# A change to a kernel

A Trainium2 kernel in Tile. Each change is traced through the code before it is run; then its result is given, and at the end why.

## The inputs

From the reference program:

~~~python
D_MODEL = 1024
BATCH = 1
SEQ = 256
DEPTH = 2
GRID_W = 64
CTX_LEN = 256
MIX_WIDTH = D_MODEL
N_BRANCH = 3
HEAD_DIM = 128
ATT_HEADS = MIX_WIDTH // HEAD_DIM
ATT_KV_HEADS = ATT_HEADS // 4
ATT_WIDTH = ATT_HEADS * HEAD_DIM
KV_WIDTH = ATT_KV_HEADS * HEAD_DIM
Q_BLOCK = 128
ROPE_THETA = 10000.0
HG_KDIM = 128
HG_HEADS = MIX_WIDTH // HG_KDIM
HG_VDIM = MIX_WIDTH // HG_HEADS
HG_KWIDTH = HG_HEADS * HG_KDIM
HG_VWIDTH = HG_HEADS * HG_VDIM
HG_CHUNK = 64
HG_MIN_F = 1e-6
HY_WIDTH = MIX_WIDTH
HY_ORDER = 2
HY_SHORT = 3
HY_BANDS = 16
HY_EMB = 1 + 2 * HY_BANDS
HY_FILTER_HIDDEN = 64
HY_FAST_DECAY = 0.3
HY_SLOW_DECAY = 1.5
HY_TARGET = 1e-2
HY_MIN_DECAY = math.log(HY_TARGET) / HY_SLOW_DECAY
HY_MAX_DECAY = math.log(HY_TARGET) / HY_FAST_DECAY
D_FF = 4 * D_MODEL
EPS = 1e-6
F32 = jnp.float32
IN_TOTAL = (ATT_WIDTH + 2 * KV_WIDTH + 3 * HG_KWIDTH + 2 * HG_VWIDTH
            + (HY_ORDER + 1) * HY_WIDTH + N_BRANCH * D_MODEL)
_first_inputs = setup_inputs
~~~

The reference program's inputs, by name, type and shape:

~~~text
x: float32 [1, 256, 1024]
c: float32 [1, 1024]
ctx: float32 [1, 256, 1024]
c_ctx: float32 [1024]
ada_w: float32 [2, 1024, 6144]
ada_b: float32 [2, 6144]
norm1_g: float32 [2, 1024]
norm2_g: float32 [2, 1024]
w_in: float32 [2, 1024, 12800]
q_norm_g: float32 [2, 128]
k_norm_g: float32 [2, 128]
hg_lb_raw: float32 [2, 2, 1024]
hg_norm_g: float32 [2, 128]
hy_short_w: float32 [2, 3, 3072]
hy_short_b: float32 [2, 3072]
hy_filt_w1: float32 [2, 33, 64]
hy_filt_b1: float32 [2, 64]
hy_filt_w2: float32 [2, 64, 64]
hy_filt_b2: float32 [2, 64]
hy_filt_w3: float32 [2, 64, 4096]
hy_freq: float32 [2, 2, 64]
hy_bias: float32 [2, 2, 1024]
w_branch: float32 [2, 3, 1024, 1024]
w_out: float32 [2, 1024, 1024]
w_mlp1: float32 [2, 1024, 4096]
w_mlp2: float32 [2, 4096, 1024]
~~~

## The kernel

This version passes the check below. Parts that the changes do not touch are left out, as marked.

~~~python
import heapq
import math
import re
from contextlib import ExitStack, contextmanager
from itertools import chain, islice
from types import SimpleNamespace
import numpy as np
import concourse.bass as bass
import concourse.tile as tile
from concourse import mybir
from concourse.masks import make_identity
F32 = mybir.dt.float32
F32R = mybir.dt.float32r
U8 = mybir.dt.uint8
BF16 = mybir.dt.bfloat16
AF = mybir.ActivationFunctionType
ALU = mybir.AluOpType
AX = mybir.AxisListType
P = 128
D = 1024
KT = D // P
NL = 256
NC = 256
NT = NL + NC
DEPTH = 2
HEADS = 8
EPS = 1e-6
MIN_F = 1e-6
ATT_SCALE = P ** -0.5
C_Q, C_K, C_V = 0, 1024, 1280
C_HQ, C_HF, C_HB, C_HI, C_HG = 1536, 2560, 3584, 4608, 5632
C_HY = 6656
C_GT = 9728
PAR = {}
# ... lines 35 to 39 left out
NPAR = _off
RING = 62
WBUF = 4
LOOK = 4
FIRST = 9
AHEAD = 2
MARGIN = 16
WINDOW = 400
GATE = 8
EARLY = 4
UPRIO = -1500.0
CAPS = {"ring": RING, "raw": WBUF, "whi": WBUF, "wlo": WBUF, "small": 32, "psum": 8}
class VT:
    __slots__ = ("name", "shape", "dt", "pool", "real", "slot", "left", "writer", "readers", "end", "live", "n")
    def __init__(self, name, shape, dt, pool):
        self.name, self.shape, self.dt, self.pool = name, tuple(shape), dt, pool
        self.real = self.slot = None
        self.left = 0
        self.writer, self.readers = None, []
        self.end = 0.0
        self.live = False
class View:
    __slots__ = ("vt", "path", "shape")
    def __init__(self, vt, path=(), shape=None):
        self.vt, self.path, self.shape = vt, path, tuple(shape if shape is not None else vt.shape)
    def __getitem__(self, idx):
        ix = idx if isinstance(idx, tuple) else (idx,)
        shp = []
        for i, n in enumerate(self.shape):
            if i >= len(ix):
                shp.append(n)
            elif isinstance(ix[i], slice):
                shp.append(len(range(*ix[i].indices(n))))
        return View(self.vt, self.path + (("getitem", idx),), shp)
    def rearrange(self, pat, **kw):
        l, r = (x.strip() for x in pat.split("->"))
        tok = lambda x: [g.strip("()").split() for g in re.findall(r"\([^)]*\)|\S+", x)]
        size = dict(kw)
        for g, n in zip(tok(l), self.shape):
            known = [size[a] for a in g if a in size]
            for a in g:
                if a not in size:
                    size[a] = n // int(np.prod(known)) if known else n
        return View(self.vt, self.path + (("rearrange", (pat, kw)),), [int(np.prod([size[a] for a in g])) for g in tok(r)])
    def unsqueeze(self, d):
        shp = list(self.shape)
        shp.insert(d, 1)
        return View(self.vt, self.path + (("unsqueeze", d),), shp)
    def to_broadcast(self, shape):
        return View(self.vt, self.path + (("to_broadcast", shape),), shape)
    def ap(self):
        a = self.vt.real
        for m, x in self.path:
            if m == "getitem":
                a = a[x]
            elif m == "rearrange":
                a = a.rearrange(x[0], **x[1])
            else:
                a = getattr(a, m)(x)
        return a
    def free(self):
        return int(np.prod(self.shape[1:]))
class Op:
    __slots__ = ("eng", "calls", "cost", "prio", "succ", "ndep", "ready", "allocs", "uses", "start", "fin", "seq", "lat")
ENGS = ("tensor", "vector", "scalar", "gpsimd", "sync")
PSUM_CAP = {"pd": 3, "pm": 6}
HELD_CAP = {"att": 2, "adaps": 1, "po": 2, "fsum": 1, "ss": 1}
class Plan:
    def __init__(self, tc):
        self.tc, self.nc = tc, tc.nc
        self.ops = []
        self.prio = 0.0
        self.dprio = None
        self.act_after = None
        self.gate = None
        self.wip = None
        self.group = None
        self.engines = {e: EngProxy(self, e) for e in ENGS}
# ... lines 118 to 198 left out
    def schedule(self, caps, margin, window):
        SEM = 200.0
# ... lines 201 to 203 left out
        wait = {e: [] for e in ENGS}
# ... lines 205 to 331 left out
    def issue(self, order, alloc):
        for o in order:
            for vt in o.allocs:
                if vt.real is None:
                    alloc(vt)
            eng = getattr(self.nc, o.eng)
            for m, a, kw in o.calls:
                res = lambda v: v.ap() if isinstance(v, View) else v
                getattr(eng, m)(*[res(v) for v in a], **{k: res(v) for k, v in kw.items()})
class EngProxy:
    def __init__(self, plan, eng):
        self.plan, self.eng = plan, eng
    def __getattr__(self, m):
        def call(*a, **kw):
            p = self.plan
            if p.group is not None:
                p.group.append((m, a, kw))
                return None
            return p.record(self.eng, [(m, a, kw)])
        return call
class Job:
    def __init__(self, src, rhs, n, evac, kind="fm", pre=None, fill=1.0):
        self.src, self.rhs, self.n, self.evac = src, rhs, n, evac
        self.kind, self.pre, self.fill = kind, pre, fill
        self.raw = self.hi = self.lo = None
class Kern:
    def __init__(self, tc, ins, out, es, dbg=None):
        self.tc, self.ins, self.out = tc, ins, out
# ... lines 360 to 367 left out
        mk = lambda name, **kw: es.enter_context(tc.tile_pool(name=name, bufs=1, **kw))
# ... lines 369 to 372 left out
    def nm(self, s):
        self.uid += 1
        return f"{s}_{self.uid}"
    def alloc(self, vt):
        if vt.pool in ("pd", "pm"):
            vt.real = self.psum.tile(list(vt.shape), vt.dt, tag=f"bank{vt.slot}", name=vt.name)
        else:
            vt.real = self.slots.tile(list(vt.shape), vt.dt, tag=f"{vt.pool}{vt.slot}", name=vt.name)
    def V(self, shape, s, dt, pool):
        return View(VT(self.nm(s), shape, dt, pool))
    def T(self, s="t", dt=F32):
        return self.V([P, 512], s, dt, "ring")
    def R(self, s="r"):
        return self.T(s, F32R)
    def PM(self, s="pm"):
        return self.V([P, 512], s, F32, "pm")
    def PD(self, s="pd"):
        return self.V([P, 512], s, F32, "pd")
    def S(self, shape, s="s", dt=F32):
        return self.V(shape, s, dt, "small")
    def fixed(self, real, shape, name, dt):
        vt = VT(name, shape, dt, "const")
        vt.real = real
        return View(vt)
    def C(self, shape, name, dt=F32):
        return self.fixed(self.cpool.tile(shape, dt, tag=name, name=name), shape, name, dt)
    def DR(self, shape, name):
        return self.fixed(self.dpool.tile(shape, F32, name=name), shape, name, F32)
    def mm3(self, ps, w, x, start, stop, skip=False):
        kw = {"skip_group_check": True} if skip else {}
        mm = self.nc.tensor.matmul
        outer, self.plan.group = self.plan.group, []
        mm(ps, lhsT=w[1], rhs=x[0], start=start, stop=False, **kw)
        mm(ps, lhsT=w[0], rhs=x[0], start=False, stop=False, **kw)
        mm(ps, lhsT=w[0], rhs=x[1], start=False, stop=stop, **kw)
        g, self.plan.group = self.plan.group, outer
        if outer is not None:
            outer += g
            return None
        return self.plan.record("tensor", g)
    @contextmanager
    def together(self):
        self.plan.group = []
        yield
        g, self.plan.group = self.plan.group, None
        self.plan.record("tensor", g)
    def mmt(self, ps, x, w, start, stop):
        mm = self.nc.tensor.matmul
        self.plan.group = []
        mm(ps, lhsT=x[0], rhs=w[0], start=start, stop=False, skip_group_check=True)
        mm(ps, lhsT=x[1], rhs=w[0], start=False, stop=False, skip_group_check=True)
        mm(ps, lhsT=x[0], rhs=w[1], start=False, stop=stop, skip_group_check=True)
        g, self.plan.group = self.plan.group, None
        return self.plan.record("tensor", g)
    def split(self, src, hi, lo, pool_lo=False, vec_hi=False):
        if vec_hi:
            self.nc.vector.tensor_copy(hi, src)
        else:
            self.nc.scalar.copy(hi, src)
        (self.nc.gpsimd if pool_lo else self.nc.vector).tensor_tensor(out=lo, in0=src, in1=hi, op=ALU.subtract)
    def load_const(self, name, shape, split=False, q=None):
        q = q or self.nc.sync
        ap = self.ins[name]
        if not split:
            t = self.C(shape, name)
            q.dma_start(out=t, in_=ap)
            return t
        n = int(np.prod(shape[1:]))
        hi = self.C([P, n], name + "_hi", F32R)
        lo = self.C([P, n], name + "_lo", F32R)
        for i in range(0, n, 512):
            t = self.T("cst")
            q.dma_start(out=t, in_=ap[:, i:i + 512])
            self.split(t, hi[:, i:i + 512], lo[:, i:i + 512])
        return hi, lo
    def dump(self, name, ap):
        if name in self.dbg:
            self.nc.sync.dma_start(out=self.dbg[name], in_=ap)
    def spawn(self, gen, line=None, depth=2):
        self.plan.prio = self.cur * 1000.0 + 500.0
        hist = self.lines.setdefault(line, [])
        if line and len(hist) >= depth:
            self.plan.wip = hist[-depth]
        for _ in gen:
            pass
        self.plan.wip = None
        hist.append(self.plan.ops[-1])
    def fill(self, gen, j0, j1, steps):
        self.fillers.append([gen, j0, j1, steps, 0])
    def run_fillers(self, i):
        self.plan.prio = i * 1000.0 + 700.0
        for f in list(self.fillers):
            gen, j0, j1, steps, did = f
            want = steps * (i - j0 + 1) / (j1 - j0) if i < j1 else 1e9
            while f[4] < want:
                f[4] += 1
                try:
                    next(gen)
                except StopIteration:
                    self.fillers.remove(f)
                    break
    def run_jobs(self):
        heads = []
        for i, j in enumerate(self.jobs):
# ... lines 477 to 499 left out
            else:
# ... lines 501 to 504 left out
                for b, ps in enumerate(acc["ps"]):
                    for c in range(2):
                        tk = slice((2 * b + c) * P, (2 * b + c + 1) * P)
                        for k in range(4):
                            xh, xl = rhs[half * 4 + k]
# ... lines 510 to 512 left out
                res = acc["ps"] if half == 1 else None
            heads.append(head)
            if res is not None:
                self.plan.prio = (i - 3) * 1000.0
# ... lines 517 to 519 left out
    def tm_jobs(self, srcs, rhs, n, evac, **kw):
        acc = {}
        for h in range(2):
            j = Job(srcs[h], rhs, n, evac, kind="tm", **kw)
            j.half, j.acc = h, acc
            self.jobs.append(j)
    def fm(self, src, rhs, n, evac, **kw):
        self.jobs.append(Job(src, rhs, n, evac, **kw))
    def setup(self):
        nc, ins = self.nc, self.ins
        self.ident = self.C([P, P], "ident")
        make_identity(self.rnc, self.ident.vt.real)
        self.ones = self.C([P, P], "ones")
        nc.vector.memset(self.ones, 1.0 / 128.0)
        self.ones1 = self.C([P, 1], "ones1")
        nc.vector.memset(self.ones1, 1.0)
        self.eps = self.C([P, 1], "epsc")
        nc.vector.memset(self.eps, EPS)
        self.par = self.load_const("par", [P, NPAR])
    def late_consts(self):
        nc, ins = self.nc, self.ins
        self.rot = self.load_const("rot", [P, P])
        self.cos = self.load_const("ropec", [P, NL])
        self.sin = self.load_const("ropes", [P, NL])
        self.rmask = self.C([P, 512], "rmask")
        nc.vector.memset(self.rmask, 1.0)
        nc.vector.memset(self.rmask.rearrange("p (c t) -> p c t", t=P)[:, :, 0:1], 0.0)
        self.masks = self.C([P, 6, P], "masks", U8)
        for i in range(2):
            t = self.T("mskf")
            nc.sync.dma_start(out=t[:, :3 * P], in_=ins["masks"][:, i * 3 * P:(i + 1) * 3 * P])
            nc.vector.tensor_copy(self.masks[:, i * 3:(i + 1) * 3, :], t[:, :3 * P].rearrange("p (m x) -> p m x", m=3))
    def pv(self, name, i, w=1):
        o, tot = PAR[name]
        return self.par[:, o + i:o + i + w]
    def ada_prep(self):
        nc = self.nc
        cv = self.C([P, 16], "cv")
        nc.sync.dma_start(out=cv, in_=self.ins["cvec"])
        nc.vector.tensor_scalar(out=self.par[:, 0:32], in0=self.par[:, 0:32], scalar1=-0.5, scalar2=None, op0=ALU.mult)
        sg = self.S([P, 16], "csg")
        self.early = [nc.scalar.activation(out=sg, in_=cv, func=AF.Sigmoid)]
        self.cs = self.C([P, 8, 32], "cs")
        nc.vector.memset(self.cs, 0.0)
        nc.vector.tensor_tensor(out=self.cs[:, :, 0:2], in0=cv.rearrange("p (k v) -> p k v", v=2),
                                in1=sg.rearrange("p (k v) -> p k v", v=2), op=ALU.mult)
        self.modb = [[self.C([P, 16, 2], f"mod{l}_{b}") for b in range(3)] for l in range(DEPTH)]
        self.amod = [[self.C([P, 8, 2], f"amod{l}_{w}") for w in range(2)] for l in range(DEPTH)]
    def modsl(self, l, c, n):
        return self.modb[l][c // 16][:, c % 16:c % 16 + n, :]
    def ada_rows(self):
        nc = self.nc
        pt = self.PM("cst")
        t = self.S([P, 16], "csv")
        nc.vector.tensor_copy(t.rearrange("p (v k) -> p k v", k=8), self.cs[:, :, 0:2])
        nc.tensor.transpose(pt[:16, :P], t, self.ident)
        t = self.T("csr")
        nc.scalar.copy(t[:16, :P], pt[:16, :P])
        dr = self.DR([16, P], "crow")
        nc.sync.dma_start(out=dr, in_=t[:16, :P])
        self.crow = self.C([P, 2, D], "crowb")
        nc.sync.dma_start(out=self.crow.rearrange("p v x -> p (v x)"),
                          in_=dr.rearrange("r x -> (r x)").unsqueeze(0).to_broadcast([P, 2 * D]))
    def ada_vec(self, l, c0, c1):
        nc = self.nc
        for ch in range(c0, c1):
            w = self.V([P, D], "adav", F32, "raw")
            nc.sync.dma_start(out=w, in_=self.ins[f"ada_t{l}"][ch - (16 if l == 0 else 0)])
            o = PAR["adab"][0] + l * 48 + ch
            m = self.modb[l][ch // 16][:, ch % 16, :]
            for v in range(2):
                junk = self.V([P, D], "junk", BF16, "ring")
                nc.vector.scalar_tensor_tensor(out=junk, in0=w, scalar=1.0, in1=self.crow[:, v, :], op0=ALU.mult, op1=ALU.mult,
                                               accum_out=m[:, v:v + 1])
            nc.vector.tensor_scalar(out=m, in0=m, scalar1=self.par[:, o:o + 1], scalar2=None, op0=ALU.add)
            for which, chunk, g in ((0, 8, "n1g"), (1, 32, "n2g")):
                if chunk <= ch < chunk + 8:
                    nc.vector.tensor_scalar(out=self.amod[l][which][:, ch - chunk, :], in0=m, scalar1=1.0,
                                            scalar2=self.pv(g, l * 8 + ch - chunk), op0=ALU.add, op1=ALU.mult)
            yield
    def ada_bank(self, l, b, wide=True):
        nc = self.nc
        ps = self.PM("adaps")
        for k in range(8):
            ws = []
            for j in range(0, 4, 2 if wide else 1):
                n = 1024 if wide else 512
                w = self.V([P, n], "adaw", F32, "raw" if wide else "ring")
                c0 = (4 * b + j) * 512
                nc.sync.dma_start(out=w, in_=self.ins["ada_w"][l, k * P:(k + 1) * P, c0:c0 + n])
                ws += [w[:, i:i + 512] for i in range(0, n, 512)]
            with self.together():
                for j in range(4):
                    nc.tensor.matmul(ps[32 * j:32 * j + 32, :], lhsT=self.cs[:, k, :], rhs=ws[j], start=k == 0, stop=k == 7)
            yield 100
        sb = self.T("adas")
        nc.scalar.copy(sb, ps)
        pt = self.PM("adat")
        for c in range(4):
            nc.tensor.transpose(pt[:, c * P:(c + 1) * P], sb[:, c * P:(c + 1) * P], self.ident)
        o = PAR["adab"][0] + l * 48 + b * 16
        nc.vector.tensor_tensor(
# ... lines 622 to 631 left out
    def norm_acc(self, m, xt, n):
        nc = self.nc
        sq = self.T("sq")[:, :n]
        nc.scalar.activation(out=sq, in_=xt, func=AF.Square, scale=1.0 / math.sqrt(8.0))
        if m == 0:
            self.sqa = sq
        elif m < 7:
            nc.gpsimd.tensor_tensor(out=self.sqa, in0=self.sqa, in1=sq, op=ALU.add)
        else:
            self.ss = self.PM("ss")
            nc.tensor.matmul(self.ss[:, :n], lhsT=self.ones, rhs=self.sqa, start=True, stop=False)
            nc.tensor.matmul(self.ss[:, :n], lhsT=self.ones, rhs=sq, start=False, stop=True)
    def rstd(self, ps, n, newton=True):
        nc = self.nc
        r = self.T("rstd")[:, :n]
        nc.scalar.activation(out=r, in_=ps, func=AF.Ln, bias=self.eps)
        nc.scalar.activation(out=r, in_=r, func=AF.Exp, scale=-0.5)
        if newton:
            t = self.T("nwt")[:, :n]
            nc.vector.tensor_tensor(out=t, in0=r, in1=r, op=ALU.mult)
            nc.vector.scalar_tensor_tensor(out=t, in0=ps, scalar=EPS, in1=t, op0=ALU.add, op1=ALU.mult)
            nc.vector.tensor_scalar(out=t, in0=t, scalar1=-0.5, scalar2=1.5, op0=ALU.mult, op1=ALU.add)
            nc.vector.tensor_tensor(out=r, in0=r, in1=t, op=ALU.mult)
        return r
    def norm_apply(self, l, which, x, n):
        nc = self.nc
        r = self.rstd(self.ss[:, :n], n, newton=False)
        t = self.T("nwt")[:, :n]
        nc.vector.scalar_tensor_tensor(out=t, in0=self.ss[:, :n], scalar=EPS, in1=r, op0=ALU.add, op1=ALU.mult)
        nc.vector.tensor_tensor(out=t, in0=t, in1=r, op=ALU.mult)
        nc.vector.scalar_tensor_tensor(out=r, in0=t, scalar=-3.0, in1=r, op0=ALU.add, op1=ALU.mult)
        A = self.amod[l][which]
        B = self.modsl(l, which * 24, 8)
        h = []
        for k in range(8):
            y, hi, lo = self.T("y"), self.R("hhi"), self.R("hlo")
            for v in range(n // 256):
                sl = slice(v * 256, (v + 1) * 256)
                nc.vector.scalar_tensor_tensor(out=y[:, sl], in0=r[:, sl], scalar=A[:, k, v:v + 1], in1=x[k][:, sl],
                                               op0=ALU.mult, op1=ALU.mult)
                nc.scalar.activation(out=hi[:, sl], in_=y[:, sl], func=AF.Identity, bias=B[:, k, v:v + 1])
                nc.vector.scalar_tensor_tensor(out=lo[:, sl], in0=y[:, sl], scalar=B[:, k, v:v + 1], in1=hi[:, sl],
                                               op0=ALU.add, op1=ALU.subtract)
            h.append((hi, lo))
        self.h = h
    def filter_tiles(self):
        self.hd = [[[self.DR([P, 1024], f"hd{l}_{o}_{b}") for b in range(4)] for o in range(2)] for l in range(DEPTH)]
        self.fr = [self.C([P, 16], f"fr{l}") for l in range(DEPTH)]
    def filter_consts(self):
        self.dft = self.load_const("dft", [P, 4 * P], split=True)
        yield 0
        self.idft = self.load_const("idft", [P, 4 * NL], split=True)
        yield 0
    def sine(self, ps, bcol, fcol, rows):
        nc = self.nc
        n = 256
        a = self.T("sina")[:rows, :n]
        nc.vector.tensor_scalar(out=a, in0=ps, scalar1=bcol, scalar2=fcol, op0=ALU.add, op1=ALU.mult)
        t = self.T("sint")[:rows, :n]
        magic = 12582912.0
        nc.vector.tensor_scalar(out=t, in0=a, scalar1=1.0 / (2 * math.pi), scalar2=magic, op0=ALU.mult, op1=ALU.add)
        nc.vector.tensor_scalar(out=t, in0=t, scalar1=magic, scalar2=None, op0=ALU.subtract)
        c1 = 6.28125
        c2 = float(np.float32(2 * math.pi - c1))
        nc.vector.scalar_tensor_tensor(out=a, in0=t, scalar=-c1, in1=a, op0=ALU.mult, op1=ALU.add)
        nc.vector.scalar_tensor_tensor(out=a, in0=t, scalar=-c2, in1=a, op0=ALU.mult, op1=ALU.add)
        nc.vector.tensor_scalar(out=a, in0=a, scalar1=3.1415925, scalar2=-3.1415925, op0=ALU.min, op1=ALU.max)
        o = self.T("sino")[:rows, :n]
        self.early.append(nc.scalar.activation(out=o, in_=a, func=AF.Sin))
        return o
    def filters_mlp(self, l):
        nc, ins = self.nc, self.ins
        w12 = self.T("w12")
        nc.sync.dma_start(out=w12[:, :452], in_=ins["fmlp"][l])
        zt = w12[:, 196:452]
        ps = self.PM("f1")
        nc.tensor.matmul(ps[:64, :256], lhsT=w12[:33, 0:64], rhs=zt[:33, :256], start=True, stop=True)
        h1 = self.sine(ps[:64, :256], w12[:64, 192:193], w12[:64, 193:194], 64)
        ps = self.PM("f2")
        nc.tensor.matmul(ps[:, :256], lhsT=w12[:64, 64:192], rhs=h1, start=True, stop=True)
        h2 = self.sine(ps[:, :256], w12[:, 194:195], w12[:, 195:196], P)
        keep = self.C([P, 256], f"h2_{l}", F32R)
        nc.vector.tensor_copy(keep, h2)
        nc.vector.tensor_tensor(out=keep[64:, :], in0=h2[64:, :], in1=keep[64:, :], op=ALU.subtract)
        return keep
    def filters_main(self, l, h2, late=()):
        nc, ins = self.nc, self.ins
        sums = self.PM("fsum")
        fc = []
        for half in range(2):
            t, hi, lo = self.T("fct"), self.R("fch"), self.R("fcl")
            nc.sync.dma_start(out=t, in_=ins["fcos"][:, half].rearrange("p k x -> p (k x)"))
            self.split(t, hi, lo)
            fc.append((hi, lo))
        for cq in range(4):
            win = []
            for dr in range(2):
                t = self.T("win")
                nc.sync.dma_start(out=t, in_=ins["window"][cq, dr])
                win.append(t)
            for o in range(2):
                w3, w3h, w3l = self.T("w3"), self.R("w3h"), self.R("w3l")
                nc.sync.dma_start(out=w3, in_=ins["hy_filt_w3"][l, cq, o])
                self.split(w3, w3h, w3l)
                fb = []
                for dr in range(2):
                    ps = self.PM("fps")
                    for half in range(2):
                        for i, w in enumerate((w3h, w3l)):
                            nc.tensor.matmul(ps[:, half * 256:(half + 1) * 256], lhsT=h2[:, half * P:(half + 1) * P],
                                             rhs=w[:, dr * 256:(dr + 1) * 256], start=i == 0, stop=i == 1)
                    t = self.T("ffb")
                    nc.vector.tensor_tensor(out=t, in0=ps, in1=win[dr], op=ALU.mult)
                    fb.append(t)
                s, d = self.T("fs"), self.T("fd")
                nc.gpsimd.tensor_tensor(out=s, in0=fb[0], in1=fb[1], op=ALU.add)
                nc.gpsimd.tensor_tensor(out=d, in0=fb[0], in1=fb[1], op=ALU.subtract)
                for t in fb:
                    nc.scalar.activation(out=t, in_=t, func=AF.Abs)
                nc.vector.tensor_tensor(out=fb[0], in0=fb[0], in1=fb[1], op=ALU.add)
                nc.gpsimd.tensor_tensor(out=fb[0][:, :256], in0=fb[0][:, :256], in1=fb[0][:, 256:], op=ALU.add)
                sd = []
                for t in (s, d):
                    hi, lo = self.R("fsh"), self.R("fsl")
                    self.split(t, hi, lo)
                    sd.append((hi, lo))
                with self.together():
                    for c in range(2):
                        i = o * 8 + cq * 2 + c
                        nc.tensor.matmul(sums[:, i:i + 1], lhsT=fb[0][:, c * P:(c + 1) * P], rhs=self.ones1, start=True, stop=True)
                prio, u = self.plan.prio, cq * 2 + o
                if u < len(late):
                    self.plan.prio = late[u]
                for kind in range(2):
                    ps = self.PM("fh")
                    for par in range(2):
                        for half in range(2):
                            fs = slice(kind * 256 + par * P, kind * 256 + (par + 1) * P)
                            self.mm3(ps[:, par * 256:(par + 1) * 256], [t[:, fs] for t in fc[half]],
                                     [t[:, half * 256:(half + 1) * 256] for t in sd[kind]], half == 0, half == 1)
                    t = self.T("fhs")
                    nc.scalar.copy(t, ps)
                    nc.scalar.dma_start(out=self.hd[l][o][cq][:, kind * 512:(kind + 1) * 512], in_=t)
                self.plan.prio = prio
                yield 0
        tmp = self.S([P, 16], "frt")
        nc.vector.tensor_scalar(out=tmp, in0=sums[:, 0:16], scalar1=EPS, scalar2=None, op0=ALU.add)
        nc.vector.reciprocal(out=self.fr[l], in_=tmp)
    def softplus_parts(self, z, n):
        nc = self.nc
        t = self.T("sp")[:, :n]
        nc.scalar.activation(out=t, in_=z, func=AF.Abs)
        nc.scalar.activation(out=t, in_=t, func=AF.Exp, scale=-1.0)
        nc.scalar.activation(out=t, in_=t, func=AF.Ln, bias=1.0)
        nc.vector.scalar_tensor_tensor(out=t, in0=z, scalar=0.0, in1=t, op0=ALU.min, op1=ALU.subtract)
        return t
    def hg_lower(self):
        nc = self.nc
        r = self.par[:, PAR["lbraw"][0]:PAR["lbraw"][0] + 32].rearrange("p (l x) -> p l x", l=2)
        mx = self.S([P, 16], "lbm")
        e = self.S([P, 2, 16], "lbe")
        nc.vector.tensor_tensor(out=mx, in0=r[:, 0], in1=r[:, 1], op=ALU.max)
        for i in range(2):
            nc.vector.tensor_tensor(out=e[:, i], in0=r[:, i], in1=mx, op=ALU.subtract)
        nc.scalar.activation(out=e, in_=e, func=AF.Exp)
        nc.vector.tensor_tensor(out=mx, in0=e[:, 0], in1=e[:, 1], op=ALU.add)
        nc.vector.reciprocal(out=mx, in_=mx)
        for i in range(2):
            nc.vector.tensor_tensor(out=e[:, i], in0=e[:, i], in1=mx, op=ALU.mult)
        self.lb = self.C([P, 16], "lb")
        self.olb = self.C([P, 16], "olb")
        nc.vector.tensor_tensor(out=self.lb, in0=e[:, 0], in1=e[:, 1], op=ALU.add)
        nc.vector.tensor_tensor(out=self.lb, in0=self.lb, in1=e[:, 0], op=ALU.subtract)
        nc.vector.tensor_scalar(out=self.olb, in0=self.lb, scalar1=-1.0, scalar2=1.0, op0=ALU.mult, op1=ALU.add)
    def hg_z(self, l, dr, hd, z):
        nc = self.nc
        ls = self.softplus_parts(z, 512)
# ... lines 809 to 822 left out
    def hg_scan(self, l, hd, st, nq, outs):
        nc = self.nc
        V, A, G, PE = nc.vector, nc.scalar, nc.gpsimd, nc.tensor
# ... lines 826 to 830 left out
        V.tensor_tensor_scan(out=cf, data0=self.rmask, data1=lf, initial=0.0, op0=ALU.mult, op1=ALU.add)
        V.tensor_tensor_scan(out=cb[:, ::-1], data0=self.rmask, data1=lb_[:, ::-1], initial=0.0, op0=ALU.mult, op1=ALU.add)
# ... lines 833 to 922 left out
        ps = self.PM("scd")
# ... lines 924 to 942 left out
        pss = self.PM("oss")
# ... lines 944 to 946 left out
        V.scalar_tensor_tensor(out=o[:, :nq], in0=po[:, :nq], scalar=self.pv("hgn", l), in1=sil[:, :nq], op0=ALU.mult, op1=ALU.mult)
        V.tensor_tensor(out=o[:, :nq], in0=o[:, :nq], in1=r, op=ALU.mult)
        self.dump(f"hg{l}_{hd}", o)
        yield 1300
    def hgrn_jobs(self, l, nq):
# ... lines 952 to 956 left out
        for pr in range(4):
            vt = {}
            def ev_v(pss, vt=vt):
                vt[0], vt[1] = self.T("v0"), self.T("v1")
                nc.scalar.copy(vt[0], pss[0])
                nc.scalar.copy(vt[1], pss[1])
            self.tm_jobs(wk(l, "tm", C_HI + pr * 256), rhs, 512, ev_v)
            for hd in (2 * pr, 2 * pr + 1):
                st[hd] = {"v": vt}
                def ev_z(z, hd=hd, dr=0):
                    s = st[hd]
                    s["kf" if dr == 0 else "kb"], s["lf" if dr == 0 else "lb"] = self.hg_z(l, dr, hd, z)
                def ev_q(z, hd=hd):
                    t = self.T("hq")
                    nc.scalar.copy(t[:, :nq], z)
                    st[hd]["q"] = t
                def ev_g(z, hd=hd):
                    t = self.softplus_parts(z, nq)
                    nc.scalar.activation(out=t, in_=t, func=AF.Exp)
                    nc.vector.tensor_tensor(out=t, in0=t, in1=z, op=ALU.mult)
                    st[hd]["sil"] = t
                    self.hg[hd] = self.T("hgo")
                    self.spawn(self.hg_scan(l, hd, st[hd], nq, self.hg), "hg", 3)
# ... lines 980 to 983 left out
    def hyena_unit(self, l, segs, u, outs):
        nc = self.nc
        V, A, G, PE = nc.vector, nc.scalar, nc.gpsimd, nc.tensor
# ... lines 987 to 989 left out
        one = segs[0][0] == segs[1][0]
# ... lines 991 to 1092 left out
    def rope_norm(self, raw, n, g, newton, outs):
        nc = self.nc
        V, A, G, PE = nc.vector, nc.scalar, nc.gpsimd, nc.tensor
        sq = self.T("qsq")[:, :n]
        A.activation(out=sq, in_=raw[:, :n], func=AF.Square)
        ps = self.PM("qss")
        PE.matmul(ps[:, :n], lhsT=self.ones, rhs=sq, start=True, stop=True)
        V.tensor_scalar(out=raw[:, :n], in0=raw[:, :n], scalar1=g, scalar2=None, op0=ALU.mult)
# ... lines 1101 to 1104 left out
        V.tensor_tensor(out=t[:, :NL], in0=pr[:, :NL], in1=self.sin, op=ALU.mult)
        G.tensor_tensor(out=raw[:, :NL], in0=raw[:, :NL], in1=self.cos, op=ALU.mult)
        G.tensor_tensor(out=raw[:, :NL], in0=raw[:, :NL], in1=t[:, :NL], op=ALU.add)
        V.tensor_tensor(out=raw[:, :n], in0=raw[:, :n], in1=r, op=ALU.mult)
        self.split(raw[:, :n], outs[0][:, :n], outs[1][:, :n])
        yield 2600
    def att_block(self, l, grp, qb, qs, ks, vs):
        nc = self.nc
        V, A, G, PE = nc.vector, nc.scalar, nc.gpsimd, nc.tensor
# ... lines 1114 to 1150 left out
    def att_jobs(self, l, nq):
# ... lines 1152 to 1156 left out
        for g in range(2):
            def ev_k(z, g=g):
                t = self.T("kraw")
                nc.scalar.copy(t, z)
                ks[g] = (self.R("khi"), self.R("klo"))
                self.spawn(self.rope_norm(t, 512, self.pv("kg", l), True, ks[g]))
            self.fm(self.win_src(l, "fm", C_K + g * P), rhs, 512, ev_k)
        def ev_v(pss):
            for b in range(2):
                vs[0][b], vs[1][b] = self.R("avh"), self.R("avl")
                self.split(pss[b], vs[0][b], vs[1][b])
        self.tm_jobs(self.win_src(l, "tm", C_V), rhs, 512, ev_v)
        for hd in range(8):
            def ev_q(z, hd=hd):
                t = self.T("qraw")
                nc.scalar.copy(t[:, :nq], z)
                qs[hd] = (self.R("qhi"), self.R("qlo"))
                self.att[hd] = self.T("atto")
                self.spawn(self.rope_norm(t, nq, self.pv("qg", l), False, qs[hd]))
                if hd % 4 == 3:
                    for qb in range(nq // P):
                        self.spawn(self.att_block(l, hd // 4, qb, qs, ks, vs), "att", 2)
            self.fm(self.win_src(l, "fm", C_Q + hd * P), rhs, nq, ev_q)
    def sigmoid(self, z, n):
        t = self.softplus_parts(z, n)
        self.nc.scalar.activation(out=t, in_=t, func=AF.Exp)
        return t
# ... lines 1184 to 1189 left out
            def split_act(br=br):
                pass
                acts[br] = []
                t = (self.att, self.hg, self.hy)[br]
                for k in range(8):
                    hi, lo = self.R("ahi"), self.R("alo")
                    self.split(t[k][:, :nq], hi[:, :nq], lo[:, :nq], pool_lo=(k % 2 == 1))
                    acts[br].append((hi, lo))
            def ev_g(z, br=br, m=0):
                gates[br, m] = self.sigmoid(z, nq)
            def ev_b(z, br=br, m=0, bi=bi):
                g = gates[br, m]
                nc.vector.tensor_tensor(out=g, in0=g, in1=z, op=ALU.mult)
                if bi == 0:
                    self.mrg[m] = g
                else:
                    nc.gpsimd.tensor_tensor(out=self.mrg[m], in0=self.mrg[m], in1=g, op=ALU.add)
                if bi == 2:
                    hi, lo = self.R("mhi"), self.R("mlo")
                    self.split(self.mrg[m], hi[:, :nq], lo[:, :nq])
                    self.mact[m] = (hi, lo)
# ... lines 1211 to 1221 left out
    def resid(self, l, m, ps, ga, nq, xsrc, xdst, extra=None):
# ... lines 1223 to 1235 left out
    def out_jobs(self, l, nq, xsrc, xdst):
        def pre():
            self.x = {}
        for m in range(8):
            def ev(z, m=m):
                xn = self.resid(l, m, z, 2, nq, xsrc, xdst)
                self.x[m] = xn[:, :nq]
                self.norm_acc(m, xn[:, :nq], nq)
            self.fm(self.ins["w_out"][l, m], lambda: [self.mact[k] for k in range(8)], nq, ev, pre=pre if m == 0 else None)
    def mlp_jobs(self, l, nq, xsrc, xdst, nxt):
        nc = self.nc
        acts, acc = {}, {}
        def pre():
            self.norm_apply(l, 1, self.x, nq)
        def w1(lo_, hi_):
            for qd, m in [(i // 8, i % 8) for i in range(lo_, hi_)]:
                def ev(z, m=m, qd=qd):
                    t = self.T("relu")[:, :nq]
                    nc.scalar.activation(out=t, in_=z, func=AF.Relu)
                    nc.vector.tensor_tensor(out=t, in0=t, in1=t, op=ALU.mult)
                    hi, lo = self.R("ghi"), self.R("glo")
                    self.split(t, hi[:, :nq], lo[:, :nq], pool_lo=(m % 2 == 1))
                    acts[qd, m] = (hi, lo)
                self.fm(self.ins["w_mlp1"][l, qd * 8 + m], lambda: self.h, nq, ev, pre=pre if (qd, m) == (0, 0) else None)
        def w2(qd):
            for m in range(8):
                def ev(z, m=m):
                    if qd == 0:
                        acc[m] = self.T("macc")[:, :nq]
                        nc.scalar.copy(acc[m], z)
                    elif qd < 3:
                        nc.vector.tensor_tensor(out=acc[m], in0=acc[m], in1=z, op=ALU.add)
                    else:
# ... lines 1269 to 1271 left out
                        if nxt:
                            self.x[m] = xn[:, :nq]
                            self.norm_acc(m, xn[:, :nq], nq)
                self.fm(self.ins["w_mlp2"][l, qd, m], lambda: [acts[qd, k] for k in range(8)], nq, ev)
        w1(0, 8 + AHEAD)
        for qd in range(4):
            w2(qd)
            if qd < 3:
                w1(8 * (qd + 1) + AHEAD, min(8 * (qd + 2) + AHEAD, 32))
    def win_src(self, l, kind, col):
        if kind == "fm":
            return self.ins["w_in"][l, col // P]
        return [self.ins["w_tm"][l, {C_V: 0}.get(col, 1 + (col - C_HI) // 256), h] for h in range(2)]
    def build(self):
        nc = self.nc
        pl = self.plan
        pl.prio = -9e6
        self.setup()
        self.ada_prep()
        self.ada_rows()
        h2 = [self.filters_mlp(l) for l in range(DEPTH)]
        pre = nc.scalar.preload_act_table_set("natural_log_exp_and_others")
        for i in self.early:
            i.succ.append(pre)
            pre.ndep += 1
        pl.act_after = pre
        self.xd = [[self.DR([P, 512], f"xd{i}_{m}") for m in range(8)] for i in range(3)]
        self.filter_tiles()
        filt, ada = self.filters_main(0, h2[0]), self.ada_bank(0, 0, wide=False)
        for i in range(FIRST):
            pl.dprio, pl.prio = -7e6, UPRIO
# ... lines 1303 to 1305 left out
        for m in range(8):
            t = self.T("x0")
            nc.sync.dma_start(out=t, in_=self.ins["xT"][m])
            self.x[m] = t
            self.norm_acc(m, t, 512)
        pl.dprio, pl.prio = -5e6, -7e6
        for _ in ada:
            pass
        for _ in range(9 - FIRST):
            pl.dprio, pl.prio = -4e6, UPRIO
            next(filt, None)
        pl.dprio = None
        pl.prio = -6e5
        self.hg_lower()
        self.late_consts()
        pl.prio = -5e5
        self.norm_apply(0, 0, self.x, 512)
        self.fill(self.filter_consts(), 8, 20, 8)
        self.fill(self.ada_vec(0, 16, 40), 84, 126, 25)
        self.mact, self.mrg = {}, {}
        xd = self.xd
        xsrcs = [self.ins["xT"], xd[0], xd[1], xd[2]]
        for l in range(DEPTH):
            nq = 512 if l == 0 else 256
            last = l == DEPTH - 1
            self.hgrn_jobs(l, nq)
            if l > 0:
                first = [j for j in self.jobs if j.kind == "tm"][-8]
                def pre(l=l):
                    pass
                    self.norm_apply(l, 0, self.x, 512)
# ... lines 1337 to 1344 left out
            if last:
                self.fill(self.ada_vec(1, 40, 48), mark, mark + 48, 9)
            if not last:
                n = len(self.jobs)
                self.fill(self.ada_vec(0, 40, 48), mark + 4, n - 20, 9)
                self.fill(self.ada_vec(1, 0, 40), mark + 4, n - 8, 41)
                late = [(mark + 3) * 1000.0] * EARLY + [(n + 3) * 1000.0] * (8 - EARLY)
                gen = self.filters_main(l + 1, h2[l + 1], late)
                self.fill(islice(gen, EARLY), mark - 8, mark - 2, EARLY + 1)
                self.fill(gen, n - 14, n - 4, 10 - EARLY)
        self.run_jobs()
        order = self.plan.schedule(CAPS, MARGIN, WINDOW)
        self.plan.issue(order, self.alloc)
def nqb_last(l):
    return 3 if l == 0 else 1
def body(tc, ins, out, dbg=None):
    with ExitStack() as es:
        es.enter_context(tc.manual_schedule())
        Kern(tc, ins, out, es, dbg).build()
def _consts():
# ... lines 1365 to 1373 left out
    grp = [plus[:128], minus[:128], plus[128:], minus[128:]]
    c["dft"] = np.concatenate([g[:, :128].T for g in grp], axis=1)
    c["idft"] = np.concatenate([g / 512.0 for g in grp], axis=1)
    tau = om[None, :] * t[:, None]
    fc = np.stack([np.cos(tau), -np.sin(tau)])
    c["fcos"] = fc.reshape(2, 2, 128, 256).transpose(2, 1, 0, 3)
    tl = np.linspace(0.0, 1.0, n, dtype=np.float32)[:, None]
    w = np.float32(2.0 * math.pi / n) * np.arange(n, dtype=np.float32)[:, None]
    f = np.linspace(1e-4, 15, 16, dtype=np.float32)[None, :]
    c["zfeat"] = np.concatenate([tl, np.cos(f * w), -np.sin(f * w)], axis=-1).T
    lo, hi = math.log(1e-2) / 1.5, math.log(1e-2) / 0.3
    deltas = np.abs(np.linspace(lo, hi, D, dtype=np.float32))
    win = np.exp(-tl * deltas)
    w0b = win[:128].copy()
    w0b[0] = 0.0
    c["window"] = np.stack([np.stack([win[:128], win[128:]]), np.stack([w0b, win[128:]])]).reshape(2, 2, P, 4, 256).transpose(3, 0, 2, 1, 4).reshape(4, 2, P, 512)
    inv = (10000.0 ** (-np.arange(0, 64, 2, dtype=np.float32) / 64)).astype(np.float32)
    row = np.repeat(np.arange(4), 64).astype(np.float32)
    col = np.tile(np.arange(64), 4).astype(np.float32)
    ar, ac = row[:, None] * inv, col[:, None] * inv
    ang = np.concatenate([ar, ar, ac, ac], axis=-1)
    c["ropec"], c["ropes"] = np.cos(ang).T, np.sin(ang).T
    rot = np.zeros((P, P))
    for b in (0, 64):
        for i in range(32):
            rot[b + i + 32, b + i] = -1.0
            rot[b + i, b + i + 32] = 1.0
    c["rot"] = rot
    c = {k: np.ascontiguousarray(v, dtype=np.float32) for k, v in c.items()}
    s, tt = np.meshgrid(np.arange(P), np.arange(P), indexing="ij")
    same = lambda b: s // b == tt // b
    c["masks"] = np.stack([same(64), same(32), same(16), same(8) & (s < tt), same(8) & (s > tt), s == tt],
                          axis=1).astype(np.float32).reshape(P, 6 * P)
    return c
def layout(inp):
    a = {k: np.asarray(v) for k, v in inp.items()}
    d = _consts()
    pc = lambda v: v.reshape(v.shape[:-1] + (-1, P))
    xt = np.concatenate([a["x"][0], a["ctx"][0]], axis=0)
    d["xT"] = xt.T.reshape(KT, P, NT)
    d["cvec"] = np.stack([a["c"][0], a["c_ctx"]], axis=-1).reshape(KT, P, 2).transpose(1, 0, 2).reshape(P, 16)
    d["ada_w"] = a["ada_w"][:1, :, :2048]
    wt = a["ada_w"].transpose(0, 2, 1).reshape(DEPTH * 48, P, D)
    d["ada_t0"], d["ada_t1"] = wt[16:48], wt[48:]
    tile_w = lambda w: w.reshape(DEPTH, KT, P, -1, P).transpose(0, 3, 2, 1, 4).reshape(DEPTH, -1, P, KT * P)
    d["w_in"] = tile_w(a["w_in"])
    cols = np.concatenate([a["w_in"][:, :, C_V:C_V + 256], a["w_in"][:, :, C_HI:C_HI + 1024]], axis=2)
    d["w_tm"] = cols.reshape(DEPTH, 2, 4, P, 5, 256).transpose(0, 4, 1, 3, 2, 5).reshape(DEPTH, 5, 2, P, 1024)
    d["w_branch"] = np.stack([tile_w(a["w_branch"][:, b]) for b in range(3)], axis=1)
    d["w_out"] = tile_w(a["w_out"])
    d["w_mlp1"] = tile_w(a["w_mlp1"])
    d["w_mlp2"] = np.stack([tile_w(a["w_mlp2"][:, q * D:(q + 1) * D]) for q in range(4)], axis=1)
    fv = np.stack([a["hy_filt_b1"], a["hy_freq"][:, 0], a["hy_filt_b2"], a["hy_freq"][:, 1]], axis=-1)
    fm = np.zeros((DEPTH, P, 452), np.float32)
    fm[:, :33, 0:64] = a["hy_filt_w1"]
    fm[:, :64, 64:128] = fm[:, :64, 128:192] = a["hy_filt_w2"]
    fm[:, :64, 192:196] = fm[:, 64:, 192:196] = fv
    fm[:, :33, 196:452] = d.pop("zfeat")
    d["fmlp"] = fm
    w3 = a["hy_filt_w3"].reshape(DEPTH, 64, 2, 2, 4, 256).transpose(0, 4, 2, 1, 3, 5).reshape(DEPTH, 4, 2, 64, 512)
    d["hy_filt_w3"] = np.concatenate([w3, w3], axis=3)
    par = np.zeros((P, NPAR), np.float32)
    def put(name, v):
        o, w = PAR[name]
        par[:, o:o + w] = v.reshape(w, P).T
    for name, key in (("n1g", "norm1_g"), ("n2g", "norm2_g"), ("qg", "q_norm_g"), ("kg", "k_norm_g"),
                      ("lbraw", "hg_lb_raw"), ("hgn", "hg_norm_g"), ("sw", "hy_short_w"), ("sb", "hy_short_b"),
# ... lines 1441 to 1444 left out
def kernel(**inputs):
# ... lines 1446 to 1449 left out
    for name, a in layout(inputs).items():
        arrays[f"in_{name}"] = a
        aps[name] = nc.dram_tensor(f"in_{name}", a.shape, mybir.dt.from_np(a.dtype), kind="ExternalInput").ap()
    out = nc.dram_tensor("out_0", (KT, P, NL), F32, kind="ExternalOutput").ap()
    with tile.TileContext(nc) as tc:
        body(tc, aps, out)
    r = _run(nc, [arrays], core_ids=[0])
    got = r.results[0]["out_0"]
    return np.ascontiguousarray(got.reshape(D, NL).T).reshape(1, NL, D)
~~~

## The check

Each version is built for the chip and then run in the instruction-level simulator with its race detector on. The run must end, and the outputs must be finite and agree with the reference within bounds. A version can fail by a data race, a semaphore race, a deadlock, NaN or inf, wrong values, a read of memory that it has not written, or a refusal by the build. The simulator fills memory that was never written with NaN and refuses most reads of bytes that still belong to an earlier tile. Tile gives a tile its slot at its first write; tiles of one tag take their slots in the order in which the code first writes them, while other ready work may be reordered; a deadlock over slots is found when the kernel is built.

## Change 1, to the kernel above

~~~diff
--- before.py
+++ after.py
@@ -549,6 +549,7 @@
             t = self.T("mskf")
             nc.sync.dma_start(out=t[:, :3 * P], in_=ins["masks"][:, i * 3 * P:(i + 1) * 3 * P])
             nc.vector.tensor_copy(self.masks[:, i * 3:(i + 1) * 3, :], t[:, :3 * P].rearrange("p (m x) -> p m x", m=3))
+        yield
     def pv(self, name, i, w=1):
         o, tot = PAR[name]
         return self.par[:, o + i:o + i + w]
@@ -580,6 +581,7 @@
         self.crow = self.C([P, 2, D], "crowb")
         nc.sync.dma_start(out=self.crow.rearrange("p v x -> p (v x)"),
                           in_=dr.rearrange("r x -> (r x)").unsqueeze(0).to_broadcast([P, 2 * D]))
+        yield
     def ada_vec(self, l, c0, c1):
         nc = self.nc
         for ch in range(c0, c1):
@@ -682,12 +684,12 @@
         yield 0
         self.idft = self.load_const("idft", [P, 4 * NL], split=True)
         yield 0
-    def sine(self, ps, bcol, fcol, rows):
-        nc = self.nc
-        n = 256
-        a = self.T("sina")[:rows, :n]
-        nc.vector.tensor_scalar(out=a, in0=ps, scalar1=bcol, scalar2=fcol, op0=ALU.add, op1=ALU.mult)
-        t = self.T("sint")[:rows, :n]
+    def sine(self, parts, n):
+        nc = self.nc
+        a = self.T("sina")[:, :n]
+        for i, (ps, bcol, fcol) in enumerate(parts):
+            nc.vector.tensor_scalar(out=a[:, i * 256:(i + 1) * 256], in0=ps, scalar1=bcol, scalar2=fcol, op0=ALU.add, op1=ALU.mult)
+        t = self.T("sint")[:, :n]
         magic = 12582912.0
         nc.vector.tensor_scalar(out=t, in0=a, scalar1=1.0 / (2 * math.pi), scalar2=magic, op0=ALU.mult, op1=ALU.add)
         nc.vector.tensor_scalar(out=t, in0=t, scalar1=magic, scalar2=None, op0=ALU.subtract)
@@ -696,24 +698,29 @@
         nc.vector.scalar_tensor_tensor(out=a, in0=t, scalar=-c1, in1=a, op0=ALU.mult, op1=ALU.add)
         nc.vector.scalar_tensor_tensor(out=a, in0=t, scalar=-c2, in1=a, op0=ALU.mult, op1=ALU.add)
         nc.vector.tensor_scalar(out=a, in0=a, scalar1=3.1415925, scalar2=-3.1415925, op0=ALU.min, op1=ALU.max)
-        o = self.T("sino")[:rows, :n]
+        o = self.T("sino")[:, :n]
         self.early.append(nc.scalar.activation(out=o, in_=a, func=AF.Sin))
         return o
-    def filters_mlp(self, l):
+    def filters_mlp(self):
         nc, ins = self.nc, self.ins
-        w12 = self.T("w12")
-        nc.sync.dma_start(out=w12[:, :452], in_=ins["fmlp"][l])
-        zt = w12[:, 196:452]
+        w = self.V([P, 1024], "w12", F32, "raw")
+        nc.sync.dma_start(out=w[:, :518], in_=ins["fmlp"])
+        col = lambda i: w[:, 512 + i:513 + i]
         ps = self.PM("f1")
-        nc.tensor.matmul(ps[:64, :256], lhsT=w12[:33, 0:64], rhs=zt[:33, :256], start=True, stop=True)
-        h1 = self.sine(ps[:64, :256], w12[:64, 192:193], w12[:64, 193:194], 64)
-        ps = self.PM("f2")
-        nc.tensor.matmul(ps[:, :256], lhsT=w12[:64, 64:192], rhs=h1, start=True, stop=True)
-        h2 = self.sine(ps[:, :256], w12[:, 194:195], w12[:, 195:196], P)
-        keep = self.C([P, 256], f"h2_{l}", F32R)
-        nc.vector.tensor_copy(keep, h2)
+        with self.together():
+            for l in range(DEPTH):
+                nc.tensor.matmul(ps[64 * l:64 * l + 64, :256], lhsT=w[:33, 64 * l:64 * l + 64], rhs=w[:33, 256:512],
+                                 start=True, stop=True)
+        h1 = self.sine([(ps[:, :256], col(0), col(1))], 256)
+        pss = [self.PM("f2") for l in range(DEPTH)]
+        for l, ps in enumerate(pss):
+            nc.tensor.matmul(ps[:, :256], lhsT=w[64 * l:64 * l + 64, 128:256], rhs=h1[64 * l:64 * l + 64, :],
+                             start=True, stop=True)
+        h2 = self.sine([(ps[:, :256], col(2 + 2 * l), col(3 + 2 * l)) for l, ps in enumerate(pss)], 512)
+        keep = self.C([P, 512], "h2", F32R)
+        nc.scalar.copy(keep, h2)
         nc.vector.tensor_tensor(out=keep[64:, :], in0=h2[64:, :], in1=keep[64:, :], op=ALU.subtract)
-        return keep
+        return [keep[:, 256 * l:256 * l + 256] for l in range(DEPTH)]
     def filters_main(self, l, h2, late=()):
         nc, ins = self.nc, self.ins
         sums = self.PM("fsum")
@@ -724,11 +731,8 @@
             self.split(t, hi, lo)
             fc.append((hi, lo))
         for cq in range(4):
-            win = []
-            for dr in range(2):
-                t = self.T("win")
-                nc.sync.dma_start(out=t, in_=ins["window"][cq, dr])
-                win.append(t)
+            win = self.T("win")
+            nc.sync.dma_start(out=win, in_=ins["window"][cq])
             for o in range(2):
                 w3, w3h, w3l = self.T("w3"), self.R("w3h"), self.R("w3l")
                 nc.sync.dma_start(out=w3, in_=ins["hy_filt_w3"][l, cq, o])
@@ -741,7 +745,9 @@
                             nc.tensor.matmul(ps[:, half * 256:(half + 1) * 256], lhsT=h2[:, half * P:(half + 1) * P],
                                              rhs=w[:, dr * 256:(dr + 1) * 256], start=i == 0, stop=i == 1)
                     t = self.T("ffb")
-                    nc.vector.tensor_tensor(out=t, in0=ps, in1=win[dr], op=ALU.mult)
+                    nc.vector.tensor_tensor(out=t, in0=ps, in1=win, op=ALU.mult)
+                    if dr == 1:
+                        nc.gpsimd.memset(t[0:1, 0:256], 0.0)
                     fb.append(t)
                 s, d = self.T("fs"), self.T("fd")
                 nc.gpsimd.tensor_tensor(out=s, in0=fb[0], in1=fb[1], op=ALU.add)
@@ -1288,8 +1294,7 @@
         pl.prio = -9e6
         self.setup()
         self.ada_prep()
-        self.ada_rows()
-        h2 = [self.filters_mlp(l) for l in range(DEPTH)]
+        h2 = self.filters_mlp()
         pre = nc.scalar.preload_act_table_set("natural_log_exp_and_others")
         for i in self.early:
             i.succ.append(pre)
@@ -1317,10 +1322,11 @@
         pl.dprio = None
         pl.prio = -6e5
         self.hg_lower()
-        self.late_consts()
+        self.fill(self.late_consts(), 0, 2, 1)
         pl.prio = -5e5
         self.norm_apply(0, 0, self.x, 512)
         self.fill(self.filter_consts(), 8, 20, 8)
+        self.fill(self.ada_rows(), 60, 62, 1)
         self.fill(self.ada_vec(0, 16, 40), 84, 126, 25)
         self.mact, self.mrg = {}, {}
         xd = self.xd
@@ -1384,9 +1390,7 @@
     lo, hi = math.log(1e-2) / 1.5, math.log(1e-2) / 0.3
     deltas = np.abs(np.linspace(lo, hi, D, dtype=np.float32))
     win = np.exp(-tl * deltas)
-    w0b = win[:128].copy()
-    w0b[0] = 0.0
-    c["window"] = np.stack([np.stack([win[:128], win[128:]]), np.stack([w0b, win[128:]])]).reshape(2, 2, P, 4, 256).transpose(3, 0, 2, 1, 4).reshape(4, 2, P, 512)
+    c["window"] = win.reshape(2, P, 4, 256).transpose(2, 1, 0, 3).reshape(4, P, 512)
     inv = (10000.0 ** (-np.arange(0, 64, 2, dtype=np.float32) / 64)).astype(np.float32)
     row = np.repeat(np.arange(4), 64).astype(np.float32)
     col = np.tile(np.arange(64), 4).astype(np.float32)
@@ -1423,12 +1427,15 @@
     d["w_out"] = tile_w(a["w_out"])
     d["w_mlp1"] = tile_w(a["w_mlp1"])
     d["w_mlp2"] = np.stack([tile_w(a["w_mlp2"][:, q * D:(q + 1) * D]) for q in range(4)], axis=1)
-    fv = np.stack([a["hy_filt_b1"], a["hy_freq"][:, 0], a["hy_filt_b2"], a["hy_freq"][:, 1]], axis=-1)
-    fm = np.zeros((DEPTH, P, 452), np.float32)
-    fm[:, :33, 0:64] = a["hy_filt_w1"]
-    fm[:, :64, 64:128] = fm[:, :64, 128:192] = a["hy_filt_w2"]
-    fm[:, :64, 192:196] = fm[:, 64:, 192:196] = fv
-    fm[:, :33, 196:452] = d.pop("zfeat")
+    fm = np.zeros((P, 518), np.float32)
+    fm[:33, 256:512] = d.pop("zfeat")
+    for l in range(DEPTH):
+        r = slice(64 * l, 64 * l + 64)
+        fm[:33, r] = a["hy_filt_w1"][l]
+        fm[r, 128:192] = fm[r, 192:256] = a["hy_filt_w2"][l]
+        fm[r, 512], fm[r, 513] = a["hy_filt_b1"][l], a["hy_freq"][l, 0]
+        for i, v in ((2, a["hy_filt_b2"][l]), (3, a["hy_freq"][l, 1])):
+            fm[:64, 512 + 2 * l + i] = fm[64:, 512 + 2 * l + i] = v
     d["fmlp"] = fm
     w3 = a["hy_filt_w3"].reshape(DEPTH, 64, 2, 2, 4, 256).transpose(0, 4, 2, 1, 3, 5).reshape(DEPTH, 4, 2, 64, 512)
     d["hy_filt_w3"] = np.concatenate([w3, w3], axis=3)
~~~

### Trace

1. The hunks, in order.
 - `late_consts` gains a trailing `yield`, so it becomes a generator. It makes rot, cos, sin, rmask, masks and the ring tile `mskf`.
 - `ada_rows` gains a trailing `yield`. It touches the `cst` bank, `csv`, `csr`, a DRAM row tile and `crow`.
 - `sine` takes a list of parts and uses all 128 partitions, n = 256 or 512.
 - `filters_mlp` handles both layers at once: a raw-pool tile `w12` [128,1024], one `f1` bank, two `f2` banks, and one constant `h2` [128,512].
 - `filters_main` keeps one `win` tile per cq and adds a `gpsimd.memset` on `t[0:1, 0:256]` for dr 1.
 - `build` makes one `filters_mlp()` call; `late_consts` is filled at jobs 0..2 and `ada_rows` at 60..62.
 - `_consts`: `window` becomes (4,128,512).
 - `layout`: `fmlp` becomes (128,518).

2. Generators never run? A bare call to `self.late_consts()` would now do nothing, but both calls are wrapped in `self.fill(...)`. In `run_fillers`, `want = steps * (i - j0 + 1) / (j1 - j0)`. For `late_consts` at i = 0, want = 1·1/2 = 0.5, did = 0, so `next(gen)` runs the whole body to its yield. At i = 1, want = 1 and did = 1, so nothing runs. At i = 2, want = 1e9, so StopIteration removes it. For `ada_rows`, i = 59 gives want 0, i = 60 gives 0.5 and the body runs; i = 62 removes it. Each body is recorded exactly once.

3. Names set before use? `self.crow` is read in `ada_vec`, whose first fill has j0 = 84; at i = 83 its want is 0. Others start at `mark` or `mark + 4`, in lines whose `mark` is not printed, but the first of them is for chunks 40..48 of layer 0, which follow the 16..40 range. `crow` is made at 60, and `self.cs`, its source, is made in `ada_prep`. `self.rmask` is read in `hg_scan`, spawned from `ev_g`. `self.rot` and `self.cos` belong to `rope_norm`, spawned from `ev_k` and `ev_q`. All of these run from job evacuations. The lines of `run_jobs` that place `run_fillers(i)` and the merge order are left out. The printed tail gives the evacuation stage `prio = (i - 3) * 1000.0`, which is no proof for job 0. Nothing printed uses a late constant before job 0: `norm_apply(0, 0, ...)` reads `amod`, `modb` and `ss` only, and `filters_main` none of them.

4. Do the moved constants lose an ordering? They go through `record`, as every other filler does, and readers refer to the same VT. The order of the ops is taken from recorded accesses; the priority rises from -6e5 to 700. Readers recorded later than i = 0 still follow the writers. `cpool.tile` is called at record time, before `issue`, with each constant's own name as its tag, so each constant has its place. The `crow` round trip through DRAM writes `dr` and then reads the same VT.

5. The `fmlp` columns. `fm[:33, r]` puts w1 of layer l in columns 64l..64l+63, rows 0..32. `fm[r, 128:192]` and `fm[r, 192:256]` hold w2 of layer l in rows 64l..64l+63, twice, so M = 128 gives a duplicated output, as before. zfeat sits in 256..511. Column 512 is b1 and 513 is freq0 by layer row. For l = 0, b2 and freq1 are at 514 and 515; for l = 1, at 516 and 517. The kernel reads `col(2 + 2 * l)` and `col(3 + 2 * l)`: 514/515, then 516/517. The last column is 517 < 518. The DMA fills `w[:, :518]` on 128 rows, zeros included, and no read goes past 517.

6. First matmuls. l = 0: output `ps[0:64, :256]`, lhsT `w[:33, 0:64]`, rhs `w[:33, 256:512]`. l = 1: output `ps[64:128, :256]`, lhsT `w[:33, 64:128]`. Both have `start=True` on one bank. Does the second clear the first? The Trainium skill's PSUM page states that the zero region is the bank times the quadrants written: quadrants 0,1 and then 2,3. These are disjoint, and each group is a single matmul, so nothing accumulates afterwards. Output partition 64 is one of the legal column tile starts, and both matmuls have the same row start, so no row-tile conflict on the bank arises. All 128 rows × 256 columns are written before `sine` reads `ps[:, :256]`.

7. Second matmuls. For l = 1, lhsT is `w[64:128, 128:256]` and rhs `h1[64:128, :]`: K = 64, both starting at partition 64, M = 128. The row tiles differ (0 and 64), and concurrent row tiles into one bank would collide. `pss = [self.PM("f2") for l in range(DEPTH)]` gives two simultaneously live VTs, both read by the later sine, so they have separate bank slots. That closes the collision. Three pm tiles at most are live here, against a cap of 6.

8. `sine`. Call one: one part, `a[:, 0:256]`, n = 256. Call two: i = 0 writes 0:256, i = 1 writes 256:512, n = 512; all of `a` is written before the range reduction reads it. Each tensor_scalar has one PSUM tensor input and [P,1] scalars from partition 0. Two Sin ops plus the sigmoid are in `early`, and `pre` counts each.

9. `nc.scalar.copy(keep, h2)` replaces a VectorE copy. It writes F32R, as `split` does by default for `hi`. Could the table switch spoil it, since it is recorded before `pre` but not in `early`? The Trainium skill's ScalarE page states that copy appears in every table set, so either side of the preload is correct. `keep[64:, :]` is then h2 minus the rounded value, with both inputs at partition 64, the same quadrant. Slices `256 * l` then `half * P` give [128,128], layer 0 in columns 0..255, layer 1 in 256..511, matching the order of parts.

10. The window. `win.reshape(2, P, 4, 256).transpose(2, 1, 0, 3)` is (cq, p, half, c), giving half·256 + c in the last dim, the same order as the old transpose. The old dr 1 version differed only by zero at time row 0: half 0, partition 0, i.e. `t[0, 0:256]`. The memset zeroes exactly that, inclusive of both ends. `ps[0, ...]` is finite, so a zeroed product and a memset agree.

11. The new GpSimd memset: SBUF fp32, partition 0, legal. It follows a VectorE write of the same VT and precedes the GpSimd add and subtract, the ScalarE Abs and later reads. Does `record` order a partial second write? Its body is left out, but the printed code already relies on it: `rmask` is memset to 1.0 and then partly overwritten, and `cs` likewise, across calls. Between GpSimd instructions, partition 0 belongs to core 0 both as written and as read.

12. Space and slots. Constants: 512 columns in place of 2 × 256, equal. `win` halves its ring use. `w12` takes a raw slot of [P,1024], the shape used by `ada_vec`; the first ada bank is `wide=False`, so the raw pool is otherwise idle then. `mskf` takes ring tiles during job 0 at priority 700; the allocation body of `schedule` is left out, and no printed line makes a cycle from it.

13. Weighing. No fault was found. The riskiest new access is the second-layer matmul at row tile 64 together with the first at row tile 0; the two `self.PM("f2")` tiles, both held until the second `sine`, close it. Next is the memset on the `ffb` row, ordered by its VT. Residual risk lies in the unprinted job loop and slot scheduler. The forecast is a pass.

Verdict before the run: it passes the check (chance of passing: 83 in 100).

### Result

The version passed the check.

## Why change 1 passed

A near version failed with a data race:

~~~text
PsumBankConflict: PSUM bank conflict (core 0): PE WRITE(f2_7_215) and the earlier PE WRITE(f2_7_215) both use PSUM bank 1, partitions 0-31, and nothing orders them: the earlier instruction is PE instruction #3 and engine PE is only synchronized with PE instructions through #2. PSUM collision: two Tensor Engine matmuls from different row tiles (stationary operands at SBUF partitions 0 and 64, tiling mode 64x128) write the same PSUM bank quadrant (partitions 0-127 and 0-127) without ordering. The PE array runs different row tiles of one tiling mode concurrently; on trn2 this is NRT error 1004 (PSUM_COLLISION) at 4 or more fp32 columns per matmul and silently wrong sums at 1-2 columns.
[cut]
~~~

From that version to this one:

~~~diff
--- before.py
+++ after.py
@@ -713,10 +713,9 @@
                                  start=True, stop=True)
         h1 = self.sine([(ps[:, :256], col(0), col(1))], 256)
-        ps = self.PM("f2")
-        with self.together():
-            for l in range(DEPTH):
-                nc.tensor.matmul(ps[:, 256 * l:256 * l + 256], lhsT=w[64 * l:64 * l + 64, 128:256], rhs=h1[64 * l:64 * l + 64, :],
-                                 start=True, stop=True)
-        h2 = self.sine([(ps[:, 256 * l:256 * l + 256], col(2 + 2 * l), col(3 + 2 * l)) for l in range(DEPTH)], 512)
+        pss = [self.PM("f2") for l in range(DEPTH)]
+        for l, ps in enumerate(pss):
+            nc.tensor.matmul(ps[:, :256], lhsT=w[64 * l:64 * l + 64, 128:256], rhs=h1[64 * l:64 * l + 64, :],
+                             start=True, stop=True)
+        h2 = self.sine([(ps[:, :256], col(2 + 2 * l), col(3 + 2 * l)) for l, ps in enumerate(pss)], 512)
         keep = self.C([P, 512], "h2", F32R)
         nc.scalar.copy(keep, h2)
~~~

The place most likely to break is the second filter matmul. For layer 0 its operands are `w[0:64, 128:256]` and `h1[0:64, :]`; for layer 1 they start at partition 64. These are two row tiles of the PE array, and both outputs cover all 128 partitions.

The line that keeps it right is `pss = [self.PM("f2") for l in range(DEPTH)]`. Both tiles are read by the second `sine`; here both are live together and hold different PSUM slots.

The near version had one `ps = self.PM("f2")` and sent the layers to `ps[:, 256 * l:256 * l + 256]`: disjoint columns, same bank, same quadrants. Its message names exactly that pair: stationary operands "at SBUF partitions 0 and 64", one bank, "without ordering". Grouping with `together()` fixed the issue order and did not help.

The rule is on the Trainium skill's PSUM page as well as in the message: different row tiles may not access one PSUM bank at the same time, and software must keep them apart. The skill's measurement gives error 1004 at four or more fp32 columns; here each matmul writes 256.

The first pair, into `f1`, may share a bank: both operands start at partition 0, and the outputs lie in different quadrants.

On a chip. No chip run of this version is shown, and a pass in the simulator leaves that open.

The trace in hindsight. Step 7 decided it: it named the row tiles 0 and 64, the collision in one bank, and the two live `f2` tiles. Step 6 rightly cleared the shared `f1` bank.

One false step. Step 3 says that `norm_apply(0, 0, ...)` "reads `amod`, `modb` and `ss` only"; it also reads the `x` tiles and, through `rstd`, `self.eps`. Neither is a late constant, so the step's conclusion stands.

One unproven step. Step 12: "`w12` takes a raw slot of [P,1024], the shape used by `ada_vec`; the first ada bank is `wide=False`, so the raw pool is otherwise idle then" is an inference about jobs whose loads are in left-out lines; CAPS gives `raw` as WBUF = 4, and idleness is not shown.

Steps 3, 4, 11 and 12 rested on left-out parts of `run_jobs`, `record` and `schedule`. The pass settles these doubts for the simulator: the late constants, the memset's order and the slots.

To carry over. When small-K matmuls of several layers are packed at different SBUF start partitions in one tiling mode, check that the row tiles write different PSUM banks or quadrants, or are ordered; disjoint columns of one bank quadrant are not enough.
